# A change to a kernel

A Trainium2 kernel in Tile. Each change is traced through the code before it is run; then its result is given, and at the end why.

## The inputs

From the reference program:

~~~python
D_MODEL = 1024
BATCH = 1
SEQ = 256
DEPTH = 2
N_MIXERS = 2
N_HEADS = 16
HEAD_DIM = D_MODEL // N_HEADS
MOBA_BLOCK = 256
MOBA_TOPK = 3
Q_CHUNK = 32
ROPE_THETA = 10000.0
CONV_WIDTH = 3
D_FF = 2816
RMS_EPS = 1e-6
NEG_INF = -1e30
N_CONV_LAYERS = (DEPTH + 1) // 2
N_ATTN_LAYERS = DEPTH // 2
kernel_name = "hybrid_shortconv_moba_convffn"
_drawn_inputs = setup_inputs
def setup_inputs(seed: int = 0) -> dict:
    key = jax.random.key(seed)
    ks = jax.random.split(key, 16)
    D = D_MODEL
    f32 = jnp.float32
    def nrm(k, shape, scale):
        return jax.random.normal(k, shape, dtype=f32) * scale
    return {
        "x": nrm(ks[0], (BATCH, SEQ, D), 1.0),
        "mix_norm": 1.0 + nrm(ks[1], (DEPTH, D), 0.02),
        "sc_w_in": nrm(ks[2], (N_CONV_LAYERS, D, 3 * D), D ** -0.5),
        "sc_w_conv": nrm(ks[3], (N_CONV_LAYERS, CONV_WIDTH, D), CONV_WIDTH ** -0.5),
        "sc_w_out": nrm(ks[4], (N_CONV_LAYERS, D, D), D ** -0.5),
        "moba_w_qkv": nrm(ks[5], (N_ATTN_LAYERS, D, 3 * D), D ** -0.5),
        "moba_w_o": nrm(ks[6], (N_ATTN_LAYERS, D, D), D ** -0.5),
        "ffn_norm": 1.0 + nrm(ks[7], (DEPTH, D), 0.02),
        "ffn_w_up": nrm(ks[8], (DEPTH, D, 2 * D_FF), D ** -0.5),
        "ffn_w_conv": nrm(ks[9], (DEPTH, CONV_WIDTH, 2 * D_FF), CONV_WIDTH ** -0.5),
        "ffn_w_down": nrm(ks[10], (DEPTH, D_FF, D), D_FF ** -0.5),
        "final_norm": 1.0 + nrm(ks[11], (D,), 0.02),
    }
def setup_inputs(seed=0):
    import zlib
    import numpy as np
    out = dict(_drawn_inputs(seed))
    spreads = {}
    factors = {'ffn_norm': 3.469, 'final_norm': 2.827}
    for name, (base, spread) in spreads.items():
        noise = np.random.default_rng([zlib.crc32(name.encode()), seed]).standard_normal(out[name].shape)
        drawn = base * np.exp(spread * noise) if base else spread * noise
        out[name] = __import__('jax').numpy.asarray(drawn.astype(out[name].dtype))
    for name, factor in factors.items():
        out[name] = (out[name] * factor).astype(out[name].dtype)
    return out
~~~

## The kernel

This version passes the check below.

~~~python
from contextlib import ExitStack
import numpy as np
import concourse.bass as bass
import concourse.tile as tile
from concourse import mybir
from concourse._compat import with_exitstack
F32 = mybir.dt.float32
F32R = mybir.dt.float32r
AF = mybir.ActivationFunctionType
ALU = mybir.AluOpType
P = 128
D = 1024
T = 256
DFF = 2816
NH = 16
HD = 64
ND = D // P
NF = DFF // P
EPS = 1e-6
NEG = -1e30
U = 1024
U0 = 3 * 2 * P
LAG_MIX = 2
LAG_FFN = 4
NG = 5
LOADS = 5
SPLITS = 5
AHEAD = 3
NBIG = 10
NT = 10
NPS = 7
def weight_plan():
    plan = [("first", q) for q in range(4)]
    for j in range(ND):
        if j:
            plan += [("in", 0, 1, j), ("in", 0, 2, j), ("in", 0, 0, j)]
        if j >= LAG_MIX:
            plan.append(("out", 0, j - LAG_MIX))
    plan += [("out", 0, j) for j in range(ND - LAG_MIX, ND)]
    for layer in range(2):
        if layer == 1:
            plan += [("v", h, c) for h in range(2) for c in range(4)]
            for p in range(ND):
                plan += [("q", p), ("k", p)]
            plan += [("o", p) for p in range(ND)]
        for j in range(NF):
            plan += [("up", layer, 0, j), ("up", layer, 1, j)]
            if j >= LAG_FFN:
                plan.append(("down", layer, j - LAG_FFN))
        plan += [("down", layer, j) for j in range(NF - LAG_FFN, NF)]
    return plan
PLAN = weight_plan()
INDEX = {k: i for i, k in enumerate(PLAN)}
NU = len(PLAN)
WIDTH = [U0 if k[0] == "first" else U for k in PLAN]
CHUNKS = [[0], [1], [2], [3], [4]]
while CHUNKS[-1][-1] + 1 < NU:
    _s = CHUNKS[-1][-1] + 1
    CHUNKS.append(list(range(_s, min(_s + 2, NU))))
CHUNK_OF = {u: (c, sum(WIDTH[v] for v in us if v < u)) for c, us in enumerate(CHUNKS) for u in us}
CHUNK_WIDTH = [sum(WIDTH[u] for u in us) for us in CHUNKS]
CHUNK_START = [P * sum(CHUNK_WIDTH[:c]) for c in range(len(CHUNKS))]
class InOrder:
    def __init__(self, tc, engine):
        self.tc, self.engine, self.last = tc, engine, None
    def __getattr__(self, name):
        f = getattr(self.engine, name)
        def call(*args, **kw):
            r = f(*args, **kw)
            if self.last is not None:
                self.tc.add_manual_dep(
                    r.ins,
                    self.last.name,
                    mybir.DependencyInfo(
                        mybir.DependencyClass.NoSync, mybir.DependencyReason.DATA
                    ),
                    reason="issue order",
                )
            self.last = r.ins
            return r
        return call
@with_exitstack
def trunk(ctx: ExitStack, tc: tile.TileContext, x, wall, gains, small, ropes, masks, out):
    nc = tc.nc
    V, S, G, E = (InOrder(tc, e) for e in (nc.vector, nc.scalar, nc.gpsimd, nc.tensor))
    cp = ctx.enter_context(tc.tile_pool(name="cp", bufs=1))
    wp = ctx.enter_context(tc.tile_pool(name="wp", bufs=LOADS))
    ap_ = ctx.enter_context(tc.tile_pool(name="act", bufs=2))
    pp = ctx.enter_context(tc.tile_pool(name="pp", bufs=4, space=bass.MemoryType.PSUM))
    xt = [cp.tile([P, 2, T], F32, name=f"xt{i}") for i in range(4)]
    gn_c = cp.tile([P, NG * ND], F32, name="gn_c")
    sm = cp.tile([P, 3 * ND + 2 * 3 * 2 * NF], F32, name="sm")
    rope_c = cp.tile([P, 4, T], F32, name="rope_c")
    mk = cp.tile([P, P + T + 2], F32, name="mk")
    ones = cp.tile([P, P], F32, name="ones")
    def gain(i, m):
        return gn_c[:, i * ND + m : i * ND + m + 1]
    def mix_tap(t, j):
        o = t * ND + j
        return sm[:, o : o + 1]
    def ffn_tap(layer, t, half, j):
        o = 3 * ND + ((layer * 3 + t) * 2 + half) * NF + j
        return sm[:, o : o + 1]
    state = {"dma": 0, "split": 0}
    raw, hi, lo = {}, {}, {}
    def load_chunk():
        c = state["dma"]
        state["dma"] += 1
        w = CHUNK_WIDTH[c]
        raw[c] = wp.tile([P, w], F32, name=f"raw{c}", tag="raw", bufs=LOADS)
        s = CHUNK_START[c]
        nc.sync.dma_start(raw[c], wall[s : s + P * w].rearrange("(p f) -> p f", p=P))
    def split_next():
        u = state["split"]
        if u >= NU:
            return
        state["split"] += 1
        c, o = CHUNK_OF[u]
        while state["dma"] <= min(c + LOADS - 1, len(CHUNKS) - 1):
            load_chunk()
        w = WIDTH[u]
        src = raw[c][:, o : o + w]
        hi[u] = wp.tile([P, w], F32R, name=f"hi{u}", tag="hi", bufs=SPLITS)
        lo[u] = wp.tile([P, w], F32R, name=f"lo{u}", tag="lo", bufs=SPLITS)
        S.activation(hi[u], src, AF.Copy)
        V.tensor_sub(lo[u], src, hi[u].bitcast(F32))
    def unit(key):
        u = INDEX[key]
        while state["split"] <= u:
            split_next()
        return hi[u], lo[u]
    tasks = []
    def spawn(*gens):
        tasks.extend(gens)
    def slot(splits=1):
        for _ in range(splits):
            split_next()
        for g in list(tasks):
            if next(g, StopIteration) is StopIteration:
                tasks.remove(g)
    def bank(name, tag="b"):
        return pp.tile([P, 2, T], F32, name=name, tag=tag, bufs=4)
    class Norm:
        def __init__(self):
            self.xh, self.xl, self.acc = [None] * ND, [None] * ND, None
    def xslice(m):
        return xt[m // 2][:, m % 2, :]
    def square(i, pair, nm):
        sq = ap_.tile([P, 2, T], F32, name=f"sq{i}_{pair}", tag="big", bufs=NBIG)
        S.activation(sq, xt[pair], AF.Square)
        if pair == 0:
            nm.acc = sq
        else:
            acc = ap_.tile([P, 2, T], F32, name=f"acc{i}_{pair}", tag="big", bufs=NBIG)
            G.tensor_add(acc, nm.acc, sq)
            nm.acc = acc
    def scaled(i, pair, nm):
        for m in (2 * pair, 2 * pair + 1):
            xh = ap_.tile([P, T], F32R, name=f"xh{i}_{m}", tag=f"xh{m}", bufs=1)
            xl = ap_.tile([P, T], F32R, name=f"xl{i}_{m}", tag=f"xl{m}", bufs=1)
            S.activation(xh, xslice(m), AF.Copy, scale=gain(i, m))
            V.scalar_tensor_tensor(
                xl, xslice(m), gain(i, m), xh.bitcast(F32), op0=ALU.mult, op1=ALU.subtract
            )
            nm.xh[m], nm.xl[m] = xh, xl
    def prep(i, pair, nm):
        scaled(i, pair, nm)
        square(i, pair, nm)
    def sqrt_table():
        t = ap_.tile([P, 1], F32, name="warm", tag="warm", bufs=1)
        S.activation(t, ones[:, 0:1], AF.Sqrt)
    def finish_norm(i, nm, squared=False, cols=False):
        ps = bank(f"ss{i}")
        for h in range(2):
            E.matmul(ps[:, 0, :], ones, nm.acc[:, h, :], start=h == 0, stop=h == 1)
        if cols:
            for t in range(2):
                for h in range(2):
                    E.matmul(
                        ps[:, 1, t : t + 1],
                        nm.acc[:, h, t * P : (t + 1) * P],
                        ones[:, 0:1],
                        start=False,
                        stop=h == 1,
                        skip_group_check=True,
                    )
        n = T + 2 if cols else T
        rms = ap_.tile([P, T + 2], F32, name=f"rms{i}", tag="rms", bufs=1)
        ss = ps.rearrange("p a t -> p (a t)")[:, :n]
        mean = ap_.tile([P, T + 2], F32, name=f"mean{i}", tag="mean", bufs=1)
        V.tensor_scalar(mean[:, :n], ss, 1.0 / D, EPS, op0=ALU.mult, op1=ALU.add)
        S.activation(rms[:, :n], mean[:, :n], AF.Sqrt)
        nm.r = ap_.tile([P, T + 2], F32, name=f"rstd{i}", tag="rstd", bufs=2)
        V.reciprocal(nm.r[:, :n], rms[:, :n])
        if squared:
            nm.r2 = ap_.tile([P, T], F32, name=f"rstd2{i}", tag="rstd2", bufs=1)
            V.tensor_mul(nm.r2, nm.r[:, :T], nm.r[:, :T])
    def passes(dst, w, a, start, stop):
        wh, wl = w
        ah, al = a
        kw = {"skip_group_check": True}
        E.matmul(dst, wh, ah, start=start, stop=False, **kw)
        E.matmul(dst, wh, al, start=False, stop=False, **kw)
        E.matmul(dst, wl, ah, start=False, stop=stop, **kw)
    def project(dst, w, nm, ks=range(ND), start=True):
        wh, wl = w
        for k in ks:
            s = slice(k * P, (k + 1) * P)
            passes(
                dst, (wh[:, s], wl[:, s]), (nm.xh[k], nm.xl[k]), start=start and k == 0, stop=k == ND - 1
            )
    class Accum:
        def __init__(self, name):
            self.b = [bank(f"{name}{i}", tag="a") for i in range(4)]
        def add(self, key, a, first, last, ms=range(ND)):
            wh, wl = unit(key)
            for m in ms:
                s = slice(m * P, (m + 1) * P)
                passes(
                    self.b[m // 2][:, m % 2, :],
                    (wh[:, s], wl[:, s]),
                    a,
                    start=first and m % 2 == 0,
                    stop=last,
                )
        def finish(self, keys, parts, then):
            for pair in range(4):
                for m in (2 * pair, 2 * pair + 1):
                    for n, (key, a) in enumerate(zip(keys, parts)):
                        self.add(key, a, False, n == len(keys) - 1, [m])
                V.tensor_add(xt[pair], xt[pair], self.b[pair])
                then(pair)
                if pair % 2:
                    slot()
    def split_act(h, l, v):
        S.activation(h, v, AF.Copy)
        V.tensor_sub(l, v, h.bitcast(F32))
    def half_tile(name):
        return ap_.tile([P, T], F32, name=name, tag="t", bufs=NT)
    def pair_tile(name):
        return ap_.tile([P, 2, T], F32, name=name, tag="big", bufs=NBIG)
    def split_tiles(name):
        return tuple(
            ap_.tile([P, T], F32R, name=name + c, tag="ps" + c, bufs=NPS) for c in "hl"
        )
    def taps(y, src, w):
        S.activation(y, src, AF.Copy, scale=w(2))
        V.scalar_tensor_tensor(y[:, 1:], src[:, : T - 1], w(1), y[:, 1:], op0=ALU.mult, op1=ALU.add)
        V.scalar_tensor_tensor(y[:, 2:], src[:, : T - 2], w(0), y[:, 2:], op0=ALU.mult, op1=ALU.add)
    nc.scalar.dma_start(gn_c, gains)
    for i in range(4):
        nc.scalar.dma_start(xt[i], x[:, 2 * i : 2 * i + 2, :])
        load_chunk()
    nc.gpsimd.dma_start(sm, small)
    nc.gpsimd.dma_start(rope_c, ropes)
    nc.gpsimd.dma_start(mk, masks)
    ident = mk[:, 0:P]
    causal1 = mk[:, P : P + T]
    causal0 = causal1[:, P:T]
    hmask = [mk[:, P + T + h : P + T + h + 1] for h in range(2)]
    V.memset(ones, 1.0)
    sqrt_table()
    nm = Norm()
    acc, ys = Accum("mo"), {}
    def mix_cv(j, cv_ps, out_y):
        cn, cv, y = (half_tile(f"{n}{j}") for n in ("cn", "cv", "y"))
        V.tensor_mul(cn, cv_ps[:, 0, :], nm0.r2)
        yield
        V.tensor_mul(cv, cv_ps[:, 1, :], cn)
        yield
        taps(y, cv, lambda t: mix_tap(t, j))
        G.tensor_mul(y, y, nm0.r[:, :T])
        out_y.append(y)
    def mix_b(j, b_ps, in_y):
        yield
        yb = half_tile(f"yb{j}")
        V.tensor_mul(yb, b_ps[:, 0, :], in_y[0])
        yield
        ys[j] = split_tiles(f"ys{j}")
        split_act(*ys[j], yb)
    nm0 = nm
    cv_ps, b_ps = bank("cv0"), bank("b0")
    dsts = (cv_ps[:, 0, :], cv_ps[:, 1, :], b_ps[:, 0, :])
    for q in range(4):
        scaled(0, q, nm)
        wh, wl = unit(("first", q))
        for k2 in range(2):
            for i, dst in enumerate(dsts):
                s = slice((2 * i + k2) * P, (2 * i + k2 + 1) * P)
                k = 2 * q + k2
                passes(
                    dst, (wh[:, s], wl[:, s]), (nm.xh[k], nm.xl[k]), start=k == 0 and i != 1, stop=k == 7
                )
    for q in range(4):
        split_next()
        square(0, q, nm)
    finish_norm(0, nm, squared=True)
    box = []
    spawn(mix_cv(0, cv_ps, box))
    slot()
    spawn(mix_b(0, b_ps, box))
    for j in range(1, ND):
        cv_ps, b_ps, box = bank(f"cv{j}"), bank(f"b{j}"), []
        project(cv_ps[:, 0, :], unit(("in", 0, 1, j)), nm)
        spawn(mix_cv(j, cv_ps, box))
        slot()
        project(cv_ps[:, 1, :], unit(("in", 0, 2, j)), nm, start=False)
        slot()
        project(b_ps[:, 0, :], unit(("in", 0, 0, j)), nm)
        spawn(mix_b(j, b_ps, box))
        slot()
        if j >= LAG_MIX:
            acc.add(("out", 0, j - LAG_MIX), ys[j - LAG_MIX], j == LAG_MIX, False)
            slot()
    while tasks:
        slot(0)
    nm = Norm()
    acc.finish(
        [("out", 0, j) for j in (ND - 2, ND - 1)],
        [ys[j] for j in (ND - 2, ND - 1)],
        lambda pair: prep(1, pair, nm),
    )
    def ffn(layer, nm, i, then):
        acc, ps = Accum(f"fo{layer}"), {}
        gus = {}
        def half(j, h, gn, y):
            V.tensor_mul(gn[:, h, :], gus[j][:, h, :], nm.r[:, :T])
            yield
            taps(y[:, h, :], gn[:, h, :], lambda t: ffn_tap(layer, t, h, j))
        def whole(j):
            gn, y = pair_tile(f"gn{layer}_{j}"), pair_tile(f"gy{layer}_{j}")
            s, p = half_tile(f"s{layer}_{j}"), half_tile(f"p{layer}_{j}")
            a = half(j, 0, gn, y)
            next(a)
            yield
            next(a, None)
            b = half(j, 1, gn, y)
            next(b)
            yield
            S.activation(s, y[:, 0, :], AF.Silu)
            next(b, None)
            yield
            V.tensor_mul(p, s, y[:, 1, :])
            yield
            ps[j] = split_tiles(f"ps{layer}_{j}")
            split_act(*ps[j], p)
        for j in range(NF):
            gu = gus[j] = bank(f"gu{layer}_{j}")
            wg, wu = unit(("up", layer, 0, j)), unit(("up", layer, 1, j))
            if j == 0:
                for ks in ((0, 1), (2, 3), (4, 5), (6, 7)):
                    project(gu[:, 0, :], wg, nm, ks)
                    project(gu[:, 1, :], wu, nm, ks, start=False)
                slot()
                finish_norm(i, nm)
                spawn(whole(j))
                slot()
            else:
                project(gu[:, 0, :], wg, nm)
                spawn(whole(j))
                slot()
                project(gu[:, 1, :], wu, nm, start=False)
                slot()
            if j >= LAG_FFN:
                acc.add(("down", layer, j - LAG_FFN), ps[j - LAG_FFN], j == LAG_FFN, False)
                slot()
        for j in range(NF - LAG_FFN, NF - 2):
            acc.add(("down", layer, j), ps[j], False, False)
            slot()
        while tasks:
            slot(0)
        sqrt_table()
        acc.finish(
            [("down", layer, j) for j in (NF - 2, NF - 1)],
            [ps[j] for j in (NF - 2, NF - 1)],
            then,
        )
    nm2 = Norm()
    ffn(0, nm, 1, lambda pair: prep(2, pair, nm2))
    nm = nm2
    vz = [cp.tile([P, NH, P], F32, name=f"vz{t}") for t in range(2)]
    rope = cp.tile([P, 4, T], F32, name="rope")
    for t in range(2):
        G.memset(vz[t], 0.0)
    def evac_v(half, vps):
        for t in range(2):
            src = vps[t].rearrange("p a t -> p (a t)").rearrange("p (h d) -> p h d", d=HD)
            for e in range(2):
                S.activation(
                    vz[t][:, half * 8 + e : half * 8 + 8 : 2, e * HD : (e + 1) * HD],
                    src[:, e::2, :],
                    AF.Copy,
                    scale=nm.r[:, T + t : T + t + 1],
                )
            yield
    def scale_rope():
        for i in range(4):
            G.tensor_mul(rope[:, i, :], rope_c[:, i, :], nm.r[:, :T])
            yield
    for half in range(2):
        vps = [bank(f"v{half}_{t}") for t in range(2)]
        for c in range(4):
            wh, wl = unit(("v", half, c))
            for k2 in range(2):
                k = 2 * c + k2
                s = slice(k2 * 512, (k2 + 1) * 512)
                for t in range(2):
                    ts_ = slice(t * P, (t + 1) * P)
                    dst = vps[t].rearrange("p a t -> p (a t)")
                    kw = {"skip_group_check": True}
                    E.matmul(dst, nm.xh[k][:, ts_], wh[:, s], start=k == 0, stop=False, **kw)
                    E.matmul(dst, nm.xl[k][:, ts_], wh[:, s], start=False, stop=False, **kw)
                    E.matmul(dst, nm.xh[k][:, ts_], wl[:, s], start=False, stop=k == 7, **kw)
            if half == 0 and c == 3:
                finish_norm(2, nm, cols=True)
                spawn(scale_rope())
            if c == 3:
                spawn(evac_v(half, vps))
            slot()
    def rotate(dst, ps, ci, tag):
        rot, t1 = half_tile(f"rot{tag}"), half_tile(f"t1{tag}")
        S.activation(rot[0:64, :], ps[64:128, :], AF.Copy)
        S.activation(rot[64:128, :], ps[0:64, :], AF.Copy)
        V.tensor_mul(t1, ps, rope[:, ci, :])
        G.tensor_mul(rot, rot, rope[:, ci + 1, :])
        yield
        V.tensor_add(dst, t1, rot)
    os_, qs, kzs, prs = {}, {}, {}, {}
    def q_task(p, ps):
        qs[p] = half_tile(f"q{p}")
        yield from rotate(qs[p], ps[:, 0, :], 0, f"q{p}")
    def k_task(p, ps):
        k = half_tile(f"k{p}")
        yield from rotate(k, ps[:, 1, :], 2, f"k{p}")
        kz = kzs[p] = pair_tile(f"kz{p}")
        for h in range(2):
            S.activation(kz[:, h, :], k, AF.Copy, scale=hmask[h])
    def scores(p):
        q, kz = qs.pop(p), kzs.pop(p)
        s0 = bank(f"s0_{p}", tag="a" if p < ND - 1 else "b")
        s1 = bank(f"s1_{p}", tag="a" if p < ND - 1 else "b")
        E.matmul(s0[:, :, :P], q[:, 0:P], kz[:, :, :P], start=True, stop=True)
        E.matmul(s1, q[:, P:T], kz, start=True, stop=True)
        spawn(softmax(p, s0, s1))
    def softmax(p, s0, s1):
        sm0, sm1 = pair_tile(f"sm0_{p}"), pair_tile(f"sm1_{p}")
        mx, nmx, sums, inv = (
            ap_.tile([P, 4], F32, name=f"{n}{p}", tag=n) for n in ("mx", "nmx", "sums", "inv")
        )
        parts = [
            (2 * h + t, src[:, h, :n], dst[:, h, :n], msk)
            for h in range(2)
            for t, (src, dst, msk, n) in enumerate(((s0, sm0, causal0, P), (s1, sm1, causal1, T)))
        ]
        for c, src, dst, msk in parts:
            V.tensor_tensor_reduce(
                dst, src, msk, op0=ALU.add, op1=ALU.max, scale=1.0, scalar=-3.0e38,
                accum_out=mx[:, c : c + 1],
            )
        V.tensor_scalar(nmx, mx, -1.0, None, op0=ALU.mult)
        yield
        for c, _, dst, _ in parts:
            S.activation(dst, dst, AF.Exp, bias=nmx[:, c : c + 1], accum_out=sums[:, c : c + 1])
        yield
        V.reciprocal(inv, sums)
        for c, _, dst, _ in parts:
            V.tensor_scalar(dst, dst, inv[:, c : c + 1], None, op0=ALU.mult)
        prs[p] = (sm0, sm1)
    def attend(p):
        sm0, sm1 = prs.pop(p)
        pts = []
        for h in range(2):
            pt = bank(f"pt{p}_{h}", tag="a" if p < ND - 2 else "b").rearrange("p a t -> p (a t)")
            E.transpose(pt[:, 0:P], sm0[:, h, 0:P], ident)
            E.transpose(pt[:, P:T], sm1[:, h, 0:P], ident)
            E.transpose(pt[:, T : T + P], sm1[:, h, P:T], ident)
            sb = pair_tile(f"ptsb{p}_{h}").rearrange("p a t -> p (a t)")[:, : T + P]
            if h == 0:
                S.activation(sb, pt[:, : T + P], AF.Copy)
            else:
                V.tensor_copy(sb, pt[:, : T + P])
            pts.append(sb)
        return pts
    def values(p, pts):
        o = bank(f"o{p}")
        kw = {"skip_group_check": True}
        for h in range(2):
            v0, v1 = vz[0][:, 2 * p + h, :], vz[1][:, 2 * p + h, :]
            E.matmul(o[:, 0, :], v0, pts[h][:, 0:T], start=h == 0, stop=False, **kw)
            E.matmul(o[:, 0, P:T], v1, pts[h][:, T : T + P], start=False, stop=h == 1, **kw)
        os_[p] = tuple(
            ap_.tile([P, T], F32R, name=f"o{c}{p}", tag=f"o{c}{p}", bufs=1) for c in "hl"
        )
        split_act(*os_[p], o[:, 0, :])
    pts = {}
    def ready(queue):
        return [min(queue)] if queue else []
    for p in range(ND):
        ps = bank(f"qk{p}")
        project(ps[:, 0, :], unit(("q", p)), nm)
        spawn(q_task(p, ps))
        slot()
        for i in ready(kzs):
            scores(i)
        for i in ready(pts):
            values(i, pts.pop(i))
        project(ps[:, 1, :], unit(("k", p)), nm, start=False)
        spawn(k_task(p, ps))
        slot()
        for i in ready(prs):
            pts[i] = attend(i)
    slot(0)
    for i in ready(kzs):
        scores(i)
    acc = Accum("ao")
    for p in range(ND - 2):
        for i in ready(pts):
            values(i, pts.pop(i))
        for i in ready(prs):
            pts[i] = attend(i)
        acc.add(("o", p), os_[p], p == 0, False)
        slot()
    while len(os_) < ND:
        slot(0)
        for i in ready(prs):
            pts[i] = attend(i)
        for i in ready(pts):
            values(i, pts.pop(i))
    nm = Norm()
    acc.finish(
        [("o", p) for p in (ND - 2, ND - 1)],
        [os_[p] for p in (ND - 2, ND - 1)],
        lambda pair: prep(3, pair, nm),
    )
    nmf = Norm()
    ffn(1, nm, 3, lambda pair: square(4, pair, nmf))
    finish_norm(4, nmf)
    for pair in range(4):
        o = pair_tile(f"of{pair}")
        for m in (2 * pair, 2 * pair + 1):
            V.scalar_tensor_tensor(
                o[:, m % 2, :], xslice(m), gain(4, m), nmf.r[:, :T], op0=ALU.mult, op1=ALU.mult
            )
        (nc.sync if pair % 2 else nc.scalar).dma_start(out[:, 2 * pair : 2 * pair + 2, :], o)
def shape_constants():
    half = HD // 2
    inv = np.float32(10000.0) ** (-np.arange(half, dtype=np.float32) / np.float32(half))
    ang = np.arange(T, dtype=np.float32)[:, None] * inv.astype(np.float32)[None, :]
    cos, sin = np.cos(ang).T, np.sin(ang).T
    c4 = np.concatenate([cos] * 4, 0)
    s4 = np.concatenate([-sin, -sin, sin, sin], 0)
    scale = np.float32(HD**-0.5)
    ropes = np.stack([c4 * scale, s4 * scale, c4, s4], 1).astype(np.float32)
    masks = np.zeros((P, P + T + 2), np.float32)
    masks[:, :P] = np.eye(P)
    row, col = np.arange(P)[:, None], np.arange(P)[None, :]
    masks[:, 2 * P : 3 * P] = np.where(col <= row, 0.0, NEG)
    for h in range(2):
        masks[:, P + T + h] = (np.arange(P) // 32) % 2 == h
    return ropes, masks
def kernel(**inputs):
    import concourse.bacc as bacc
    from concourse.bass_utils import run_bass_kernel_spmd
    a = {k: np.asarray(v) for k, v in inputs.items()}
    def columns(w, c):
        return w[:, c].reshape(ND, P, len(c)).transpose(1, 0, 2)
    def head_columns(base, p):
        h = base + 2 * p * HD + np.arange(2 * HD).reshape(2, 2, HD // 2)
        return h.transpose(1, 0, 2).reshape(-1)
    def weight(key):
        kind = key[0]
        if kind == "first":
            w = a["sc_w_in"][0].reshape(4, 2, P, 3, ND, P)[key[1], :, :, :, 0, :]
            return w[:, :, [1, 2, 0]].transpose(1, 2, 0, 3)
        if kind == "in":
            return columns(a["sc_w_in"][0], key[2] * D + key[3] * P + np.arange(P))
        if kind == "out":
            return a["sc_w_out"][0][key[2] * P : (key[2] + 1) * P]
        if kind == "up":
            return columns(a["ffn_w_up"][key[1]], key[2] * DFF + key[3] * P + np.arange(P))
        if kind == "down":
            return a["ffn_w_down"][key[1]][key[2] * P : (key[2] + 1) * P]
        if kind == "v":
            w = a["moba_w_qkv"][0][:, 2 * D + key[1] * 512 : 2 * D + (key[1] + 1) * 512]
            return w.reshape(ND, P, 512)[2 * key[2] : 2 * key[2] + 2].transpose(1, 0, 2)
        if kind in "qk":
            return columns(a["moba_w_qkv"][0], head_columns(D * "qk".index(kind), key[1]))
        return a["moba_w_o"][0][key[1] * P : (key[1] + 1) * P]
    units = [np.ascontiguousarray(weight(k)).reshape(P, -1) for k in PLAN]
    wall = np.concatenate(
        [np.concatenate([units[u] for u in us], 1).reshape(-1) for us in CHUNKS]
    )
    gains = np.stack(
        [a["mix_norm"][0], a["ffn_norm"][0], a["mix_norm"][1], a["ffn_norm"][1], a["final_norm"]]
    )
    small = np.concatenate(
        [a["sc_w_conv"][0].reshape(3 * ND, P), a["ffn_w_conv"].reshape(2 * 3 * 2 * NF, P)]
    ).T
    ropes, masks = shape_constants()
    arrays = {
        "x": a["x"][0].T.reshape(ND, P, T).transpose(1, 0, 2),
        "wall": wall,
        "gains": gains.reshape(NG * ND, P).T,
        "small": small,
        "ropes": ropes,
        "masks": masks,
    }
    arrays = {k: np.ascontiguousarray(v) for k, v in arrays.items()}
    nc = bacc.Bacc("TRN2", target_bir_lowering=False, num_devices=1)
    args = [
        nc.dram_tensor(n, v.shape, mybir.dt.from_np(v.dtype), kind="ExternalInput").ap()
        for n, v in arrays.items()
    ]
    args.append(nc.dram_tensor("out", (P, ND, T), F32, kind="ExternalOutput").ap())
    with tile.TileContext(nc) as tc:
        trunk(tc, *args)
    r = run_bass_kernel_spmd(nc, [arrays], core_ids=[0])
    got = np.asarray(r.results[0]["out"])
    return np.ascontiguousarray(got.transpose(2, 1, 0).reshape(1, T, D))
~~~

## The check

Each version is built for the chip and then run in the instruction-level simulator with its race detector on. The run must end, and the outputs must be finite and agree with the reference within bounds. A version can fail by a data race, a semaphore race, a deadlock, NaN or inf, wrong values, a read of memory that it has not written, or a refusal by the build. The simulator fills memory that was never written with NaN and refuses most reads of bytes that still belong to an earlier tile. Tile gives a tile its slot at its first write; tiles of one tag take their slots in the order in which the code first writes them, while other ready work may be reordered; a deadlock over slots is found when the kernel is built. The race detector takes semaphore waits and drains, with what follows from them, as order. Queue order serves between TensorE's matmuls and transposes, except in the row-tile case below; on another engine it does not order a compute instruction's write after an earlier compute instruction's read, whatever the distance. It also counts as data races, when nothing orders them, two engines on one PSUM bank and 32-partition quadrant, reads included; two matmuls from different row tiles of one tiling mode into one bank and quadrant; and two Pool instructions in which different Q7 cores both read or both write the same 16 partitions, the cores being counted from each operand's start partition. A wait on an engine's compute instruction covers its earlier compute instructions. Most reads of SBUF or PSUM bytes last written under another tensor's name are refused, padding included.

## Change 1, to the kernel above

~~~diff
--- before.py
+++ after.py
@@ -26,7 +26,7 @@
 LOADS = 5
 SPLITS = 5
 AHEAD = 3
-NBIG = 10
+NBIG = 14
 NT = 10
 NPS = 7
 def weight_plan():
@@ -265,7 +265,6 @@
     def mix_cv(j, cv_ps, out_y):
         cn, cv, y = (half_tile(f"{n}{j}") for n in ("cn", "cv", "y"))
         V.tensor_mul(cn, cv_ps[:, 0, :], nm0.r2)
-        yield
         V.tensor_mul(cv, cv_ps[:, 1, :], cn)
         yield
         taps(y, cv, lambda t: mix_tap(t, j))
@@ -302,9 +301,9 @@
     for j in range(1, ND):
         cv_ps, b_ps, box = bank(f"cv{j}"), bank(f"b{j}"), []
         project(cv_ps[:, 0, :], unit(("in", 0, 1, j)), nm)
-        spawn(mix_cv(j, cv_ps, box))
         slot()
         project(cv_ps[:, 1, :], unit(("in", 0, 2, j)), nm, start=False)
+        spawn(mix_cv(j, cv_ps, box))
         slot()
         project(b_ps[:, 0, :], unit(("in", 0, 0, j)), nm)
         spawn(mix_b(j, b_ps, box))
@@ -323,23 +322,15 @@
     def ffn(layer, nm, i, then):
         acc, ps = Accum(f"fo{layer}"), {}
         gus = {}
-        def half(j, h, gn, y):
-            V.tensor_mul(gn[:, h, :], gus[j][:, h, :], nm.r[:, :T])
-            yield
-            taps(y[:, h, :], gn[:, h, :], lambda t: ffn_tap(layer, t, h, j))
         def whole(j):
             gn, y = pair_tile(f"gn{layer}_{j}"), pair_tile(f"gy{layer}_{j}")
             s, p = half_tile(f"s{layer}_{j}"), half_tile(f"p{layer}_{j}")
-            a = half(j, 0, gn, y)
-            next(a)
+            V.tensor_mul(gn, gus[j], nm.r[:, None, :T].to_broadcast([P, 2, T]))
             yield
-            next(a, None)
-            b = half(j, 1, gn, y)
-            next(b)
+            for h in range(2):
+                taps(y[:, h, :], gn[:, h, :], lambda t: ffn_tap(layer, t, h, j))
             yield
             S.activation(s, y[:, 0, :], AF.Silu)
-            next(b, None)
-            yield
             V.tensor_mul(p, s, y[:, 1, :])
             yield
             ps[j] = split_tiles(f"ps{layer}_{j}")
@@ -357,9 +348,9 @@
                 slot()
             else:
                 project(gu[:, 0, :], wg, nm)
-                spawn(whole(j))
                 slot()
                 project(gu[:, 1, :], wu, nm, start=False)
+                spawn(whole(j))
                 slot()
             if j >= LAG_FFN:
                 acc.add(("down", layer, j - LAG_FFN), ps[j - LAG_FFN], j == LAG_FFN, False)
@@ -417,28 +408,22 @@
             if c == 3:
                 spawn(evac_v(half, vps))
             slot()
-    def rotate(dst, ps, ci, tag):
-        rot, t1 = half_tile(f"rot{tag}"), half_tile(f"t1{tag}")
-        S.activation(rot[0:64, :], ps[64:128, :], AF.Copy)
-        S.activation(rot[64:128, :], ps[0:64, :], AF.Copy)
-        V.tensor_mul(t1, ps, rope[:, ci, :])
-        G.tensor_mul(rot, rot, rope[:, ci + 1, :])
+    os_, qs, prs, pts = {}, {}, {}, {}
+    def rotate(p, ps):
+        rot, t1, qk, kz = (pair_tile(f"{n}{p}") for n in ("rot", "t1", "qk", "kz"))
+        S.activation(rot[0:64], ps[64:128], AF.Copy)
+        S.activation(rot[64:128], ps[0:64], AF.Copy)
+        V.tensor_mul(t1, ps, rope[:, 0:2, :])
+        G.tensor_mul(rot, rot, rope[:, 2:4, :])
         yield
-        V.tensor_add(dst, t1, rot)
-    os_, qs, kzs, prs = {}, {}, {}, {}
-    def q_task(p, ps):
-        qs[p] = half_tile(f"q{p}")
-        yield from rotate(qs[p], ps[:, 0, :], 0, f"q{p}")
-    def k_task(p, ps):
-        k = half_tile(f"k{p}")
-        yield from rotate(k, ps[:, 1, :], 2, f"k{p}")
-        kz = kzs[p] = pair_tile(f"kz{p}")
+        V.tensor_add(qk, t1, rot)
         for h in range(2):
-            S.activation(kz[:, h, :], k, AF.Copy, scale=hmask[h])
+            S.activation(kz[:, h, :], qk[:, 1, :], AF.Copy, scale=hmask[h])
+        qs[p] = (qk[:, 0, :], kz)
     def scores(p):
-        q, kz = qs.pop(p), kzs.pop(p)
-        s0 = bank(f"s0_{p}", tag="a" if p < ND - 1 else "b")
-        s1 = bank(f"s1_{p}", tag="a" if p < ND - 1 else "b")
+        q, kz = qs.pop(p)
+        s0 = bank(f"s0_{p}", tag="a" if p < ND - 3 else "b")
+        s1 = bank(f"s1_{p}", tag="a" if p < ND - 3 else "b")
         E.matmul(s0[:, :, :P], q[:, 0:P], kz[:, :, :P], start=True, stop=True)
         E.matmul(s1, q[:, P:T], kz, start=True, stop=True)
         spawn(softmax(p, s0, s1))
@@ -470,7 +455,7 @@
         sm0, sm1 = prs.pop(p)
         pts = []
         for h in range(2):
-            pt = bank(f"pt{p}_{h}", tag="a" if p < ND - 2 else "b").rearrange("p a t -> p (a t)")
+            pt = bank(f"pt{p}_{h}", tag="a" if p < ND - 3 else "b").rearrange("p a t -> p (a t)")
             E.transpose(pt[:, 0:P], sm0[:, h, 0:P], ident)
             E.transpose(pt[:, P:T], sm1[:, h, 0:P], ident)
             E.transpose(pt[:, T : T + P], sm1[:, h, P:T], ident)
@@ -492,40 +477,31 @@
             ap_.tile([P, T], F32R, name=f"o{c}{p}", tag=f"o{c}{p}", bufs=1) for c in "hl"
         )
         split_act(*os_[p], o[:, 0, :])
-    pts = {}
-    def ready(queue):
-        return [min(queue)] if queue else []
+    def attention():
+        if qs:
+            scores(min(qs))
+        if pts:
+            i = min(pts)
+            values(i, pts.pop(i))
+        if prs:
+            i = min(prs)
+            pts[i] = attend(i)
     for p in range(ND):
-        ps = bank(f"qk{p}")
-        project(ps[:, 0, :], unit(("q", p)), nm)
-        spawn(q_task(p, ps))
+        qk_ps = bank(f"qk{p}")
+        project(qk_ps[:, 0, :], unit(("q", p)), nm)
         slot()
-        for i in ready(kzs):
-            scores(i)
-        for i in ready(pts):
-            values(i, pts.pop(i))
-        project(ps[:, 1, :], unit(("k", p)), nm, start=False)
-        spawn(k_task(p, ps))
+        project(qk_ps[:, 1, :], unit(("k", p)), nm, start=False)
+        spawn(rotate(p, qk_ps))
         slot()
-        for i in ready(prs):
-            pts[i] = attend(i)
-    slot(0)
-    for i in ready(kzs):
-        scores(i)
+        attention()
     acc = Accum("ao")
     for p in range(ND - 2):
-        for i in ready(pts):
-            values(i, pts.pop(i))
-        for i in ready(prs):
-            pts[i] = attend(i)
         acc.add(("o", p), os_[p], p == 0, False)
         slot()
+        attention()
     while len(os_) < ND:
         slot(0)
-        for i in ready(prs):
-            pts[i] = attend(i)
-        for i in ready(pts):
-            values(i, pts.pop(i))
+        attention()
     nm = Norm()
     acc.finish(
         [("o", p) for p in (ND - 2, ND - 1)],
@@ -550,7 +526,7 @@
     c4 = np.concatenate([cos] * 4, 0)
     s4 = np.concatenate([-sin, -sin, sin, sin], 0)
     scale = np.float32(HD**-0.5)
-    ropes = np.stack([c4 * scale, s4 * scale, c4, s4], 1).astype(np.float32)
+    ropes = np.stack([c4 * scale, c4, s4 * scale, s4], 1).astype(np.float32)
     masks = np.zeros((P, P + T + 2), np.float32)
     masks[:, :P] = np.eye(P)
     row, col = np.arange(P)[:, None], np.arange(P)[None, :]
~~~

### Trace

**1. Hunks in order.**
- `NBIG` goes 10 to 14: SBUF tag `big`, 2048 bytes per slot per partition.
- `mix_cv` loses one yield, and its spawn moves after the second projection: tag `t`, bank `cv{j}`.
- `whole` drops `half`. One multiply covers both halves of `gus[j]` with a broadcast `nm.r`, and the spawn moves after the up projection: tags `big` and `t`, banks `gu`.
- `q_task`, `k_task` and `kzs` become one `rotate` on pair tiles `rot, t1, qk, kz`, reading `rope[:, 0:2]` and `rope[:, 2:4]`.
- `scores` and `attend` use PSUM tag `a` only for p < 5.
- `ready` becomes `attention()`; both attention loops are rescheduled.
- `ropes` is restacked.

**2. SBUF space, bytes per partition.**
- `cp`: 8192 (xt) + 160 + 1152 + 4096 + 1544 + 512 + 16384 (vz) + 4096 = 36136.
- `wp`: 5×8192 + 5×4096 + 5×4096 = 81920.
- `act`: big 14×2048 = 28672; xh and xl 16384; warm 4; rms, mean and two rstd 4128; rstd2 1024; t 10240; psh and psl 14336; four small tags 128; o tiles 16384. Sum 91300.
- Total 209356. The Trainium skill gives about 208 KiB usable, which is 212992. The margin is about 3,500. Even rounding the odd sizes up to 128 bytes costs under 2 KiB. It fits, with little to spare.

**3. Mixer order.** Does `in_y[0]` exist when `mix_b` reads it? For j=1 the second slot runs `cn` and `cv`. The third slot runs `taps` and `out_y.append(y)`, then the first yield of `mix_b(1)`. The slot of j=2 then reads `in_y[0]`. For j=0, the slot before `spawn(mix_b(0, ...))` runs the multiplies, and the first slot of j=1 appends. `ys[0]` is made at the third slot of j=1 and used at j=2; `ys[1]` at the second slot of j=2, used at j=3. For j=7, `while tasks` completes the rest. Closed by `out_y.append(y)` preceding in task order.

**4. FFN order.** `whole(j)` for j≥1 starts once both projections are emitted, so the single `V.tensor_mul(gn, gus[j], ...)` sees a complete bank. Its steps for j=1 fall at slot 1b, 2a, 2b, 3a; `ps[1]` is needed at j=5. For j=19 they fall at 19b, 19c, 20a, 20b; `ps[19]` is used after the loop. Units 20 and 21 finish in `while tasks`. With NPS=7, `ps[j-7]` was consumed at iteration j-3, earlier than its slot is wanted. For j=0, `finish_norm(i, nm)` precedes the spawn, so `nm.r` exists.

**5. New operands.** `gus[j]` is one 2 KiB bank and the only PSUM input. `nm.r[:, None, :T].to_broadcast([P, 2, T])` is a step-0 SBUF read of columns written by `V.reciprocal`; inputs may repeat elements. Whether the tile index accepts `None` is not printed, though it is an ordinary view. In `rotate`, `rot[0:64]` from `ps[64:128]` keeps partition starts at 64 and 0, with dims [2, 256] beyond. `t1` takes one PSUM and one SBUF input; the Pool multiply touches SBUF only. All full-width tiles start at partition 0. Nothing illegal is visible.

**6. Rope indices.** The new stack is c4·scale, c4, s4·scale, s4. Then `rope[:, 0:2]` multiplies q by c4·scale and k by c4, and `rope[:, 2:4]` multiplies by s4·scale and s4. This is the old arithmetic. `scale_rope` writes rows 0 to 3 at half 0 c=3 and half 1 c=0, 1, 2, before the first `rotate`. Values agree.

**7. PSUM sharing.** In `rotate`, ScalarE and VectorE read one bank. Is that a collision? Tile's same-bank tracking serialises two engines within a tensor, so waits separate them. The k projection uses `start=False` in columns 256 to 511 after the q group's `start` cleared the bank's bits; by the Trainium skill's PSUM page, a clear bit means overwrite. Closed.

**8. Attention schedule.** `rotate(p)` runs at slot b of p and slot a of p+1. `scores(p-1)` is emitted at the end of p. Softmax steps follow at p+1 a, p+1 b, p+2 a counted from the `scores` iteration. In a middle trip p=4: `scores(3)`, `values(0)`, `attend(1)`. At p=7: `scores(6)`, `values(3)`, `attend(4)`. Then output trips: 0 gives `scores(7)`, `values(4)`, `attend(5)`; 1 gives `values(5)`; 2 gives `attend(6)`; 3 gives `values(6)`, `attend(7)`; 4 gives `values(7)`. The adds use o0 to o5 at trips 0 to 5; o4 was made at trip 0 and o5 at trip 1, so no key is missing. `finish` finds o6 and o7.

**9. Tag `a` against the accumulator.** The `ao` banks are first written at trip 0 and hold all four slots until `finish`. Any later `a` tile would hang. `scores(4)` is at p=5 and `attend(4)` at p=7, both before. `scores(5)` to `scores(7)` and `attend(5)` to `attend(7)` use `b`, by `p < ND - 3`. The copies of `pt3` and `pt4` precede the accumulator. Closed by that threshold.

**10. Tag `b`, four slots.** At p=6: qk6, s0_5, s1_5, o2. At p=7, qk7 is written before the softmax of 5 is emitted, but qk6 and o2 already have emitted readers. s0_6 and s1_6 follow softmax 5's first step. At trip 0: s0_7, s1_7, o4, pt5_0, pt5_1. For pt5_1, s0_7 and s1_7 are still unread; o4 was read by `split_act` and pt5_0 by the h=0 copy, both emitted earlier. Must pt5_1 take the oldest slot, s0_7? Then `V.tensor_copy(sb, ...)` would precede softmax 7 on VectorE and a cycle would form. Tile allocates from a pool of free slots, so the slot of o4 serves. Trip 1 runs softmax 7 before o5. Closed by the free pool.

**11. Tag `big`, fourteen slots.** Each middle trip writes qk, kz, sm0, sm1, rot, t1 and two ptsb: eight. Fourteen back from qk is sm0 of a pair already transposed; from sm0 is an added `rot`; from `rot` is a ptsb consumed by `values`; from ptsb is a qk read by `scores`. Even in strict rotation every release is emitted earlier. The sums of squares after the last trip reuse consumed tiles.

**12. Weight splits.** Slots still follow unit use one for one: two per up pair, one per down, two per q and k, one per o. The removed `slot(0)` split nothing. Splitting five ahead therefore still waits only on emitted matmuls.

**13. Names and unwritten bytes.** The SBUF tile and the bank both called `qk{p}` repeat a name. The unchanged code already has `s0_5` as a half tile and as a bank, in the same two memories, so the builder tolerates it. `rot` is filled by its two halves; `qk` and `kz` are written whole; `sm0` is read only in the written `[:, h, :P]`.

**14. Weighing.** No order, value or bank fault stands. The riskiest new access is pt5_1 in tag `b`, closed by o4 being read before it; the SBUF margin and the broadcast view come next. The forecast is a pass.

Verdict before the run: it passes the check (chance of passing: 77 in 100).

### Result

The version passed the check.

## Why change 1 passed

A near version deadlocked:

~~~text
DeadlockException: Deadlock detected!
Tile raw71_4747 (needed by I-4748, InstDMACopy from kernel.py::112) is waiting for a slot of tag 'raw' of pool 'wp' (bufs=5); all of that tag's slots are held by raw66_4153, raw67_4259, raw68_4374, raw69_4489, raw70_4604.
Tile hi128_4675 (needed by I-4677, InstActivation from kernel.py::69) is waiting for a slot of tag 'hi' of pool 'wp' (bufs=5); all of that tag's slots are held by hi123_4376, hi124_4442, hi125_4491, hi126_4557, hi127_4606.
Tile ao2_4649 (needed by I-4663, InstMatmult from kernel.py::69) is waiting for a slot of tag 'a' of pool 'pp' (bufs=4); all of that tag's slots are held by ao0_4647, ao1_4648, s0_6_4622, s1_6_4623.
[cut]
~~~

From that version to this one:

~~~diff
--- before.py
+++ after.py
@@ -27,5 +27,5 @@
 SPLITS = 5
 AHEAD = 3
-NBIG = 10
+NBIG = 14
 NT = 10
 NPS = 7
@@ -423,6 +423,6 @@
     def scores(p):
         q, kz = qs.pop(p)
-        s0 = bank(f"s0_{p}", tag="a" if p < ND - 1 else "b")
-        s1 = bank(f"s1_{p}", tag="a" if p < ND - 1 else "b")
+        s0 = bank(f"s0_{p}", tag="a" if p < ND - 3 else "b")
+        s1 = bank(f"s1_{p}", tag="a" if p < ND - 3 else "b")
         E.matmul(s0[:, :, :P], q[:, 0:P], kz[:, :, :P], start=True, stop=True)
         E.matmul(s1, q[:, P:T], kz, start=True, stop=True)
@@ -456,5 +456,5 @@
         pts = []
         for h in range(2):
-            pt = bank(f"pt{p}_{h}", tag="a" if p < ND - 2 else "b").rearrange("p a t -> p (a t)")
+            pt = bank(f"pt{p}_{h}", tag="a" if p < ND - 3 else "b").rearrange("p a t -> p (a t)")
             E.transpose(pt[:, 0:P], sm0[:, h, 0:P], ident)
             E.transpose(pt[:, P:T], sm1[:, h, 0:P], ident)
~~~

It could most easily have broken where tag `a`, with four slots, passes to `Accum("ao")`. At output trip 0, `acc.add` writes all four `ao` banks before `slot()` runs softmax 6, the first reader of s0_6 and s1_6.

The near version kept those two in `a`, since 6 < `ND - 1`. Its message says so: ao2 waits while ao0, ao1, s0_6 and s1_6 hold the tag. hi128 waits for hi123, and unit 123 is `("o", 0)`, the weight of that very `acc.add`. `slot()` splits unit 128 before softmax 6, and `InOrder` keeps VectorE in that order. So ao2 needs softmax 6, softmax 6 follows split 128, and split 128 needs the matmuls into ao2. The message is cut, so this last link is read from the code.

`p < ND - 3` puts scores 5 to 7 in `b`; the last `a` scores, 4, are read during p=6. The same bound on `pt` matters: `attend(5)` falls after trip 0's `acc.add`, and in `a` would likely wait on held `ao` banks (not run alone). The rule comes from the code and the message: an earlier-emitted tile must not need a slot whose reader is ordered behind it.

On a chip. No chip run of this version is shown, and a pass in the simulator leaves that open.

The trace in hindsight. Step 9 decided it: the `ao` banks hold all four `a` slots, and the threshold moves late scores and transposes to `b`. Step 8's schedule supports it and recounts correctly.

Step 4 is false in "Units 20 and 21 finish in `while tasks`". `whole(20)` takes its four steps at 20b, 20c, 21a and 21b; `whole(21)` ends in the `slot()` after the add of 19. Both are done before `while tasks`, and the conclusion is unharmed.

Step 12 is false in "waits only on emitted matmuls": in `finish`, the `slot()` after pair 1 splits a unit into the slot of the first of the two `keys`, whose matmuls for pairs 2 and 3 are emitted later. Those matmuls need nothing behind that split on ScalarE or VectorE, so no cycle forms; `finish` is unchanged code.

Step 5 left the `None` index open and step 10 rested on slots being taken from a free pool; the pass settles that this version builds with both. Step 2's 209356 bytes recounts, and the build found room.

To carry over. When attention banks share a PSUM tag with a later accumulator, list the last tiles of that tag and check that each one's readers are emitted before the accumulator's first matmuls, whenever a reschedule moves scores or transposes later.
